# A change to a kernel

A Trainium2 kernel in Tile. Each change is traced through the code before it is run; then its result is given, and at the end why.

## The inputs

From the reference program:

~~~python
D_MODEL = 1024
BATCH = 1
SEQ = 1024
DEPTH = 1
GRID_W = 64
CTX_LEN = 256
MLSTM_HEADS = 4
MLSTM_DH = 128
MLSTM_W = MLSTM_HEADS * MLSTM_DH
MLSTM_CHUNK = 64
QK_CONV = 3
N_GATES = 4 * MLSTM_HEADS
ATTN_HEADS = 8
KV_HEADS = 2
ATTN_DH = 64
ATTN_W = ATTN_HEADS * ATTN_DH
KV_W = KV_HEADS * ATTN_DH
GQA_GROUP = ATTN_HEADS // KV_HEADS
WINDOW = 128
ATTN_BLOCK = 128
ROPE_BASE = 10000.0
ROPE_AXIS_PAIRS = ATTN_DH // 4
MIX_W = MLSTM_W + ATTN_W
IN_SPLITS = (2 * MLSTM_W, 3 * MLSTM_W, 4 * MLSTM_W, 4 * MLSTM_W + N_GATES,
             4 * MLSTM_W + N_GATES + ATTN_W, 4 * MLSTM_W + N_GATES + ATTN_W + KV_W)
IN_COLS = 4 * MLSTM_W + N_GATES + ATTN_W + 2 * KV_W
D_FF = 2816
FFN_CONV = 3
EPS = 1e-6
POOL_WINDOWS = (2, 4, 8, 16)
POOL_GROUP = D_MODEL // 8
POOL_WIDTH = len(POOL_WINDOWS) * POOL_GROUP
DIL_PAIRS = ((128, 1), (512, 4), (2048, 16))
DIL_HEADS_PER_GROUP = 4
DIL_HEADS = len(DIL_PAIRS) * DIL_HEADS_PER_GROUP
DIL_HEAD_DIM = 64
REL_BUCKETS = 32
def setup_inputs(seed=0):
    out = dict(first_inputs(seed))
    for name, value in second_inputs(seed + 1).items():
        if name != "x":
            out[name + "_2"] = value
    return out
def setup_inputs(seed=0):
    import zlib
    import numpy as np
    out = dict(_drawn_inputs(seed))
    spreads = {}
    factors = {'ctx': 2.746,
     'norm_mix': 8.0,
     'norm_ffn': 7.132,
     'qk_conv_b': 64.0,
     'mlstm_norm': 8.0,
     'attn_sink': 8.0,
     'ffn_conv_b': 8.0,
     'attn_norm_g_2': 4.157,
     'pool_scale_2': 6.547,
     's5_a_re_2': 64.0,
     's5_a_im_2': 28.352,
     's5_log_dt_2': 30.144,
     's5_b_re_2': 40.448,
     's5_b_im_2': 39.688,
     's5_c_re_2': 40.776,
     's5_c_im_2': 39.776,
     'ffn_norm_g_2': 13.094,
     'final_norm_g_2': 8.019,
     'rel_bias_2': 3.092}
    for name, (base, spread) in spreads.items():
        noise = np.random.default_rng([zlib.crc32(name.encode()), seed]).standard_normal(out[name].shape)
        drawn = base * np.exp(spread * noise) if base else spread * noise
        out[name] = jnp.asarray(drawn.astype(out[name].dtype))
    for name, factor in factors.items():
        out[name] = (out[name] * factor).astype(out[name].dtype)
    return out
~~~

## The kernel

This version passes the check below. Parts that the changes do not touch are left out, as marked.

~~~python
import math
from contextlib import ExitStack
import numpy as np
import concourse.bass as bass
import concourse.tile as tile
from concourse import mybir
F32 = mybir.dt.float32
F32R = mybir.dt.float32r
BF16 = mybir.dt.bfloat16
AF = mybir.ActivationFunctionType
ALU = mybir.AluOpType
AX = mybir.AxisListType
PSUM = bass.MemoryType.PSUM
DRAM = bass.MemoryType.DRAM
P = 128
D = 1024
T = 1024
KC = D // P
SLOT = 8 * 129
NCTX = 256
# ... lines 21 to 70 left out
    cos = np.zeros((P, T), np.float32)
    sin = np.zeros((P, T), np.float32)
    for p in range(P):
        d = p % 64
        ax, half, i = d // 32, (d % 32) // 16, d % 16
        ang = ((r if ax == 0 else c) * inv[i]).astype(np.float32)
        cos[p] = np.cos(ang)
        sin[p] = np.sin(ang) * (-1.0 if half == 0 else 1.0)
# ... lines 79 to 106 left out
def layout(i):
    A = {}
# ... lines 109 to 116 left out
    W = 512
    o = 0
    qm, km, vm, om = (w_in[:, j * W : (j + 1) * W] for j in range(4))
# ... lines 120 to 122 left out
    qa = w_in[:, o : o + 512]
    o += 512
    ka = w_in[:, o : o + 128]
    va = w_in[:, o + 128 : o + 256]
    A["w_tm"] = np.ascontiguousarray(np.concatenate([vm, va, gates], 1).reshape(KC, P, 656))
    perm = [h for j in range(4) for h in (j, j + 4)]
    qa = qa.reshape(D, 8, 64)[:, perm].reshape(D, 512)
    A["w_fm1"] = fm(np.concatenate([km, qm, om, qa, ka], 1))
    A["gate_b"] = np.ascontiguousarray(i["gate_b"].reshape(1, 16))
    cw = i["qk_conv_w"][0]
# ... lines 133 to 214 left out
class Kern:
    def __init__(self, ctx, tc, A, OUT, dbg):
        self.ctx, self.tc, self.nc, self.A, self.OUT, self.dbg = ctx, tc, tc.nc, A, OUT, dbg
        self.n = 0
# ... lines 219 to 225 stand in the diff
        self.dp = pool("dp", 1, space=DRAM)
    def nm(self, s):
        self.n += 1
        return f"{s}_{self.n}"
    def big(self, name="t", dt=F32):
        return self.slot(name, dt)[:, 0:T]
    def slot(self, name="t", dt=F32):
        return self.s4.tile([P, SLOT], dt, tag="s4", name=self.nm(name))
    def small(self, w, name="c", bufs=None):
        return self.sm.tile([P, w], F32, tag=f"sm{w}", name=self.nm(name), bufs=bufs or 4)
    def pmm(self):
        return self.mm.tile([P, T], F32, tag="mm", name=self.nm("mm"))
    def pax(self, w=512):
        return self.ax.tile([P, w], F32, tag="ax", name=self.nm("ax"))
    def c(self, name):
        o, w = CONST_W[name]
        return self.const[:, o : o + w]
    def smc(self, name, j):
        o, w = SM[name]
        return self.smalls[:, o + j : o + j + 1]
    def setup(self):
        nc, cp, A = self.nc, self.cp, self.A
# ... lines 248 to 254 left out
        self.identb = cp.tile([P, P], BF16, name="identb")
        nc.vector.tensor_copy(self.identb, self.c("ident"))
    def load_w(self, src, kw):
        nc = self.nc
        w = self.wp.tile([P, kw], F32, tag="w", name=self.nm("w"), bufs=3)
        nc.sync.dma_start(w, src)
        hi = self.wp.tile([P, kw], F32R, tag="wh", name=self.nm("wh"))
        lo = self.wp.tile([P, kw], F32R, tag="wl", name=self.nm("wl"))
        nc.scalar.activation(hi, w, AF.Copy)
        nc.vector.tensor_tensor(lo, w, hi.bitcast(F32), ALU.subtract)
        return hi, lo
    def gemm(self, hi, lo, targets, first=True, last=True, k0=0):
        nc = self.nc
        n = len(targets[0][1])
        for k in range(n):
            wh = hi[:, (k0 + k) * P : (k0 + k + 1) * P]
            wl = lo[:, (k0 + k) * P : (k0 + k + 1) * P]
            s = first and k == 0
            e = last and k == n - 1
            for ps, xh, xl in targets:
                nc.tensor.matmul(ps, lhsT=wh, rhs=xh[k], start=s, stop=False)
            for ps, xh, xl in targets:
                nc.tensor.matmul(ps, lhsT=wh, rhs=xl[k], start=False, stop=False)
            for ps, xh, xl in targets:
                nc.tensor.matmul(ps, lhsT=wl, rhs=xh[k], start=False, stop=e)
    def xtargets(self, ps, xh, xl):
        return [
            (ps[:, h * 512 : (h + 1) * 512], [t[:, h * 512 : (h + 1) * 512] for t in xh], [t[:, h * 512 : (h + 1) * 512] for t in xl])
            for h in range(2)
        ]
    def split(self, src, hi, lo, scale=None):
        nc = self.nc
        if scale is None:
            nc.scalar.activation(hi, src, AF.Copy)
            nc.vector.tensor_tensor(lo, src, hi.bitcast(F32), ALU.subtract)
        else:
            nc.scalar.activation(hi, src, AF.Copy, scale=scale)
            nc.vector.scalar_tensor_tensor(lo, src, scale, hi.bitcast(F32), ALU.mult, ALU.subtract)
# ... lines 293 to 301 left out
        for _ in range(3):
# ... lines 303 to 305 left out
    def sumsq(self, acc, x, first, g=None, w=T):
        nc = self.nc
        kw = {} if g is None else {"scale": g}
        if first:
            nc.scalar.activation(acc[:, :w], x, AF.Square, **kw)
        else:
            sq = self.big("sq")
            nc.scalar.activation(sq[:, :w], x, AF.Square, **kw)
            nc.vector.tensor_tensor(acc[:, :w], acc[:, :w], sq[:, :w], ALU.add)
# ... lines 315 to 317 left out
        ps = self.pax(2 * nb)
# ... lines 319 to 337 left out
    def rstd(self, acc, ntok):
        nc = self.nc
        nb = ntok // P
        v, y = self.small(nb, "v"), self.small(nb, "y")
        nc.vector.tensor_scalar(v, self.colsum(acc, ntok), 1.0 / D, EPS, ALU.mult, ALU.add)
        self.rsqrt(y, v, nb)
        return self.bcast(y, ntok)
# ... lines 345 to 356 left out
    def norm_split(self, x, r, g, s, hi, lo, w):
        nc = self.nc
        t = self.big("nt")
        nc.vector.tensor_tensor(t[:, :w], x, r, ALU.mult)
        h = self.big("nh")
        if s is None:
            nc.scalar.activation(h[:, :w], t[:, :w], AF.Copy, scale=g)
        else:
            nc.scalar.activation(h[:, :w], t[:, :w], AF.Identity, scale=g, bias=s)
        nc.scalar.activation(hi, h[:, :w], AF.Copy)
        nc.vector.tensor_tensor(lo, h[:, :w], hi.bitcast(F32), ALU.subtract)
# ... lines 368 to 380 stand in the diff
        nc.sync.dma_start(self.badaT, A["b_ada"])
        for a in (8, 32):
# ... lines 383 to 408 stand in the diff
            nc.sync.dma_start(
# ... lines 410 to 445 stand in the diff
        nc.vector.memset(G, 0.0)
        vx, va = [], []
        for b in range(5):
# ... lines 449 to 461 stand in the diff
            for b in range(10):
                ps = self.pax()
                pa = ps[:, :cw]
                for k in range(KC):
# ... lines 466 to 476 left out
                v = ep.tile([P, P], F32, tag="va", name=self.nm("va"), bufs=10)
# ... lines 478 to 480 left out
                for d, i in ((0, b), (1, ib)):
                    nc.vector.tensor_tensor(
                        G[:, :, d, i, :],
                        ps[:, 256 + 8 * d : 264 + 8 * d].rearrange("p (g h) -> p g h", g=2),
# ... lines 485 to 570 stand in the diff
            nc.sync.dma_start(t, A["xT"][m * P : (m + 1) * P, :])
            hi, lo = self.load_w(A["w_out"][m], D)
            ps = self.pmm()
            self.gemm(hi, lo, self.xtargets(ps, yh, yl))
            nc.vector.scalar_tensor_tensor(t, ps, self.adaT[:, 16 + m : 17 + m], t, ALU.mult, ALU.add)
            xs.append(t)
# ... lines 577 to 582 stand in the diff
        kx = [self.big("k0x"), self.big("k1x")]
        for v in range(2):
            nc.gpsimd.memset(kx[v], 0.0)
            nc.sync.dma_start(kx[v][64 * v : 64 * v + 64, :], kd[64 * v : 64 * v + 64, :])
        kc = (kc0, kc1)
        q = []
        for j in range(4):
# ... lines 590 to 599 stand in the diff
            W = nk * P
            tq = slice(n * P, (n + 1) * P)
            pv = self.pax()
            for v in range(2):
                mx, den = self.small(4, "mx"), self.small(4, "den")
                ss = []
                for j in range(4):
                    ps = self.pmm()
                    nc.tensor.matmul(ps[:, 0:256], lhsT=q[j][:, tq], rhs=kc[v], start=True, stop=True)
# ... lines 609 to 615 stand in the diff
                        mask = self.const[:, o : o + 768].rearrange("p (a c) -> p a c", a=2)[:, :, 0:256]
                        sw, pw = (t.rearrange("p (a c) -> p a c", a=2) for t in (sw, pw))
                    nc.vector.tensor_tensor_reduce(sw, pw, mask, 1.0, -3e38, ALU.add, ALU.max, mx[:, j : j + 1])
# ... lines 619 to 631 left out
                for k in range(nk):
# ... lines 633 to 635 left out
                    t = self.sm.tile([P, 512], F32, tag="it", name=self.nm("pt"), bufs=2)
                    if k % 2:
                        nc.vector.tensor_copy(t, pt)
                    else:
                        nc.scalar.activation(t, pt, AF.Copy)
# ... lines 641 to 649 stand in the diff
        nc.vector.scalar_tensor_tensor(y[:, 1:w], ps[:, 0 : w - 1], self.smc(wn + "0", j), y[:, 1:w], ALU.mult, ALU.add)
        nc.vector.scalar_tensor_tensor(y[:, 0 : w - 1], ps[:, 1:w], self.smc(wn + "2", j), y[:, 0 : w - 1], ALU.mult, ALU.add)
    def mlstm(self, ep, km, kc, qm, vx, so, G):
        nc = self.nc
        ID, ones = self.c("ident"), self.ones
        t128 = lambda n: ep.tile([P, P], F32, tag="t_" + n, name=self.nm(n))
# ... lines 656 to 658 left out
        e, lf = t128("br"), t128("lf")
# ... lines 660 to 666 left out
        b, cums = t128("b"), t128("cums")
# ... lines 668 to 688 left out
        pm = self.pax(64)
# ... lines 690 to 693 left out
        M = t128("M")
        nc.vector.tensor_tensor_scan(M, br, self.c("wmask")[:, 0:P], m0c, ALU.max, ALU.add)
        Mn = t128("Mn")
# ... lines 697 to 702 left out
        emt, wst, ast, m0b = t128("emt"), t128("wst"), t128("ast"), t128("m0b")
        nc.vector.tensor_tensor(emt, cums, q[:, 0:128], ALU.add)
        nc.scalar.activation(emt, emt, AF.Exp, scale=-1.0)
        nc.vector.tensor_copy(m0b, q[:, 128:256])
        nc.vector.tensor_tensor(wst, b, q[:, 256:384], ALU.subtract)
        nc.scalar.activation(wst, wst, AF.Exp)
# ... lines 709 to 727 stand in the diff
                nc.tensor.transpose(kT[n // 4][:, (n % 4) * P : (n % 4 + 1) * P], src, ID)
            kw = []
            for d in range(2):
                t = self.big("kw").rearrange("p (n e) -> p n e", n=8)
                tc_ = ep.tile([P, 2, P], F32, tag="kwc", name=self.nm("kwc"), bufs=2)
# ... lines 733 to 748 left out
            for d in range(2):
                S = self.slot("st").rearrange("p (n e) -> p n e", n=8)
                prev = None
                for i0 in range(0, 9, 3):
                    pp = self.pax()
# ... lines 754 to 757 left out
                    for i in range(i0, i0 + 3):
                        o = (i - i0) * 129
                        c = col(d, i, h)
                        if i == 0:
                            dst = ep.tile([P, 129], F32, tag="st0", name=self.nm("st0"), bufs=2)
                            nc.vector.tensor_copy(dst, pp[:, o : o + 129])
                        else:
                            dst = S[:, i - 1, :]
# ... lines 766 to 772 left out
            for half in range(2):
# ... lines 774 to 777 left out
                for d in range(2):
                    pd = self.pax()
                    for j in range(4):
                        c = col(d, blk(d, half * 4 + j + 2), h)
                        nc.tensor.matmul(
# ... lines 783 to 787 left out
                            skip_group_check=True,
                        )
                    it = self.sm.tile([P, 512], F32, tag="it", name=self.nm("it"), bufs=2)
                    dt = self.sm.tile([P, 512], F32, tag="dt", name=self.nm("dt"), bufs=2)
# ... lines 792 to 798 stand in the diff
                    sl = slice(half * 512, half * 512 + 512)
                    nc.vector.scalar_tensor_tensor(PT[d][:, sl], ps, sc, dt, ALU.mult, ALU.mult)
                    nc.vector.tensor_tensor(QI[d][:, sl], qm[h][:, sl], it, ALU.mult)
# ... lines 802 to 827 left out
                            nc.vector.scalar_tensor_tensor(t, o, r, t, ALU.mult, ALU.add)
# ... lines 829 to 835 stand in the diff
            nc.vector.tensor_reduce(out=v, in_=sq.rearrange("p (n e) -> p n e", n=8), op=ALU.add, axis=AX.X)
            nc.vector.tensor_scalar(v, v, 1.0 / 128, EPS, ALU.mult, ALU.add)
            y = self.small(8, "hy")
# ... lines 839 to 842 left out
            for half in range(2):
                pt = self.pax()
                for j in range(4):
                    n = half * 4 + j
# ... lines 847 to 857 stand in the diff
            for k in range(KC):
                self.sumsq(acc, xs[k], k == 0)
            r = self.rstd(acc, T)
            hh, hl = [], []
            for k in range(KC):
# ... lines 863 to 866 left out
            j0 = 0
            for pn in PIECES1:
                gh, gl = [], []
                for j in range(j0, j0 + pn):
# ... lines 871 to 874 left out
                    pv = self.pmm()
                    self.gemm(hi, lo, self.xtargets(pv, hh, hl))
                    y = tmp("y")
                    c = lambda i: cw[:, i * 22 + j : i * 22 + j + 1]
                    nc.scalar.activation(y, pa, AF.Identity, scale=c(1), bias=c(3))
                    nc.vector.scalar_tensor_tensor(y[:, 1:T], pa[:, 0 : T - 1], c(0), y[:, 1:T], ALU.mult, ALU.add)
# ... lines 881 to 887 stand in the diff
                for m in range(KC):
                    hi, lo = self.load_w(A["w_down"][m, :, j0 * P : (j0 + pn) * P], pn * P)
                    ps = self.pmm()
                    self.gemm(hi, lo, self.xtargets(ps, gh, gl))
                    nc.vector.scalar_tensor_tensor(xs[m], ps, self.adaT[:, 40 + m : 41 + m], xs[m], ALU.mult, ALU.add)
# ... lines 893 to 896 left out
    def block2_norm(self, xs):
        nc, A = self.nc, self.A
        acc, accg = self.big("acc"), self.big("accg")
# ... lines 900 to 905 left out
        self.xh, self.xl, self.xd = [], [], []
# ... lines 907 to 919 left out
    def tm_weights(self, src, cw):
        nc = self.nc
        wh, wl = [], []
        per = T // cw
# ... lines 924 to 938 left out
    def spill(self, name, t):
        d = self.dp.tile([P, T], F32, name=self.nm(name), tag=self.nm(name))
        self.nc.sync.dma_start(d, t)
        return d
    def stick(self):
        nc, tc, A = self.nc, self.tc, self.A
        out = []
        with tc.tile_pool(name="sb", bufs=1) as fp:
# ... lines 947 to 980 left out
            for h in range(4):
                q, k = qk[h]
                o = self.big("osb")
                for Q in range(2):
                    po = self.pax()
                    S = half("S")
# ... lines 987 to 1018 left out
    def dilated(self):
        nc, tc, A = self.nc, self.tc, self.A
        ID = self.c("ident")
        out = []
        with tc.tile_pool(name="dl", bufs=1) as fp:
# ... lines 1024 to 1031 left out
            for g, dil in enumerate((1, 4, 8)):
# ... lines 1033 to 1067 left out
                for m in range(4):
# ... lines 1069 to 1071 left out
                    pv = ps.rearrange("p (l s) -> p l s", s=dil)
# ... lines 1073 to 1088 left out
                nt = [self.big("num") for _ in range(2)]
                for n in range(8):
                    prev = n > 0 if g == 0 else (n % 2 == 1 if g == 1 else False)
# ... lines 1092 to 1098 stand in the diff
                        ps = self.pax()
                        for r in range(2):
# ... lines 1101 to 1111 left out
                    for c in range(c0, 256, P):
                        pp = self.pax()
# ... lines 1114 to 1121 left out
                    pv = self.pax(256)
# ... lines 1123 to 1188 left out
    def s5(self):
        nc, tc, A = self.nc, self.tc, self.A
        ID = self.c("ident")
        V, G = nc.vector, nc.gpsimd
        out = []
        with tc.tile_pool(name="s5", bufs=1) as fp:
# ... lines 1195 to 1313 left out
            for tau in range(8):
                ps = self.pax()
                self.tm_gemm(ps, lambda x: x[:, tau:T:8], wh, wl)
                for q in range(4):
                    nc.scalar.activation(X[q][:, :, tau, :], ps[:, q * P : (q + 1) * P].rearrange("p (g c) -> p g c", g=8), AF.Copy)
            db = self.big("db")[:, 0:512]
            nc.sync.dma_start(db, A["s5_d"][0].partition_broadcast(P))
            KD = self.dp.tile([32, 16, 240], F32, name=self.nm("KD"), tag="KD")
            zz = self.big("zz")
# ... lines 1323 to 1329 stand in the diff
                CL = fp.tile([P, 8, 9, 16], F32, tag="CL", name=self.nm("CL"))
                CT = fp.tile([P, 8, 9, 16], F32, tag="CT", name=self.nm("CT"))
                b4 = lambda x: x.unsqueeze(2).to_broadcast([P, 8, 9, 16])
                l4 = lambda x: x[:, gs, :].unsqueeze(3).to_broadcast([P, 8, 9, 16])
# ... lines 1334 to 1367 left out
                pc, pss, t8 = (fp.tile([P, 8, 1], F32, tag="ph" + n, name=self.nm("ph")) for n in "cst")
# ... lines 1369 to 1404 left out
                S = v8(self.big("S"))
# ... lines 1406 to 1428 left out
                Yg = self.big("Yg").rearrange("p (k f) -> p k f", k=8)
                nc.scalar.activation(Yg.rearrange("p k (g c) -> p g k c", g=8), Y, AF.Gelu_apprx_tanh)
# ... lines 1431 to 1441 stand in the diff
                ps = []
                for j in (m, 4 + m):
                    hi, lo = self.load_w(A["w_glu"][j], 512)
                    p = self.pmm()
# ... lines 1446 to 1454 left out
    def pool(self):
        nc, tc, A = self.nc, self.tc, self.A
        out = []
        with tc.tile_pool(name="po", bufs=1) as fp:
            rec = fp.tile([P, 16], F32, name="rec")
            nc.sync.dma_start(rec, A["pool_rec"])
            wp = fp.tile([P, 4, P], F32, name="pw")
            nc.sync.dma_start(wp, A["pool_w"].rearrange("g c d -> c g d"))
            for g in range(4):
                hi, lo = self.load_w(A["w_pool"][g], D)
                ps = self.pmm()
                self.gemm(hi, lo, self.xtargets(ps, self.xh, self.xl))
                u = self.big("u")
                nc.scalar.activation(u, ps, AF.Copy)
                s = u
                for e in range(g + 1):
                    k = 1 << e
                    n = self.big("ws")
                    nc.vector.tensor_tensor(n[:, k:T], s[:, k:T], s[:, 0 : T - k], ALU.add)
                    nc.vector.tensor_copy(n[:, 0:k], s[:, 0:k])
                    s = n
                w = 2 << g
                p = self.big("p")
                nc.vector.tensor_tensor(p[:, 0:w], s[:, 0:w], rec[:, 0:w], ALU.mult)
                nc.vector.tensor_tensor(p[:, 0:w], p[:, 0:w], u[:, 0:w], ALU.subtract)
                nc.vector.scalar_tensor_tensor(p[:, w:T], s[:, w:T], 1.0 / w, u[:, w:T], ALU.mult, ALU.subtract)
                py = self.pmm()
                for c in range(2):
                    nc.tensor.matmul(py[:, c * 512 : (c + 1) * 512], lhsT=wp[:, g, :], rhs=p[:, c * 512 : (c + 1) * 512], start=True, stop=True)
                y = self.big("yp")
                nc.scalar.activation(y, py, AF.Copy, scale=self.smc("pool_scale", g))
                self.dump(f"ypool{g}", y)
                out.append(self.spill("yp", y))
        return out
    def merge(self, ys):
        nc, tc, A = self.nc, self.tc, self.A
        mg = []
        for b in range(4):
            yh, yl = [], []
            for d in ys[b]:
# ... lines 1495 to 1497 left out
                self.split(t, hi, lo, scale=0.5 if b == 3 else None)
                yh.append(hi)
                yl.append(lo)
            for m in range(KC):
                hi, lo = self.load_w(A["w_gate"][b, m], D)
                pg = self.pmm()
                self.gemm(hi, lo, self.xtargets(pg, self.xh, self.xl))
                g = self.big("g")
                nc.scalar.activation(g, pg, AF.Tanh, scale=0.5)
                kw = len(yh) * P
                hi, lo = self.load_w(A[f"w_br{b}"][m], kw)
                pb = self.pmm()
                self.gemm(hi, lo, self.xtargets(pb, yh, yl))
                if b == 0:
                    t = self.big("mg")
                    nc.vector.scalar_tensor_tensor(t, g, 1.0, pb, ALU.add, ALU.mult)
                    mg.append(t)
                else:
                    nc.vector.scalar_tensor_tensor(g, g, 1.0, pb, ALU.add, ALU.mult)
                    nc.gpsimd.tensor_tensor(mg[m], mg[m], g, ALU.add)
        mh, ml = [], []
        for m in range(KC):
            self.dump(f"mg{m}", mg[m])
            hi, lo = self.big("mh", F32R), self.big("ml", F32R)
            self.split(mg[m], hi, lo, scale=0.5)
            mh.append(hi)
            ml.append(lo)
        xs = []
        for m in range(KC):
            t = self.big("x")
            nc.sync.dma_start(t, self.xd[m])
            hi, lo = self.load_w(A["w_out2"][m], D)
            ps = self.pmm()
            self.gemm(hi, lo, self.xtargets(ps, mh, ml))
# ... lines 1532 to 1535 left out
    def block2_ffn(self, xs):
        nc, tc, A = self.nc, self.tc, self.A
        acc = self.big("acc")
# ... lines 1539 to 1541 left out
        hh, hl = [], []
# ... lines 1543 to 1547 left out
        with tc.tile_pool(name="f2", bufs=1) as fp:
            j0 = 0
            for pn in PIECES1:
                gh, gl = [], []
                for j in range(j0, j0 + pn):
                    hi, lo = self.load_w(A["w_up2"][j], D)
                    pa = self.pmm()
                    self.gemm(hi, lo, self.xtargets(pa, hh, hl))
# ... lines 1556 to 1565 stand in the diff
                for m in range(KC):
                    hi, lo = self.load_w(A["w_down2"][m, :, j0 * P : (j0 + pn) * P], pn * P)
                    ps = self.pmm()
                    self.gemm(hi, lo, self.xtargets(ps, gh, gl))
                    nc.vector.tensor_tensor(xs[m], ps, xs[m], ALU.add)
                j0 += pn
        acc = self.big("acc")
# ... lines 1573 to 1578 left out
def build(nc, tc, A, OUT, dbg=None):
    with ExitStack() as ctx:
        K = Kern(ctx, tc, A, OUT, dbg)
        K.setup()
        xs = K.block1_mix()
        K.block1_ffn(xs)
        K.block2_norm(xs)
        ys = {}
        ys[2] = K.stick()
        ys[1] = K.dilated()
        ys[3] = K.s5()
        ys[0] = K.pool()
        xs = K.merge(ys)
        K.block2_ffn(xs)
def kernel(**inputs):
    import concourse.bacc as bacc
    from concourse.bass_utils import run_bass_kernel_spmd
    arrays = layout({n: np.asarray(v) for n, v in inputs.items()})
    nc = bacc.Bacc("TRN2", target_bir_lowering=False, num_devices=1)
    A, maps = {}, {}
    for n, a in arrays.items():
        maps[f"in_{n}_dram"] = a
        A[n] = nc.dram_tensor(f"in_{n}_dram", a.shape, mybir.dt.from_np(a.dtype), kind="ExternalInput").ap()
# ... lines 1602 to 1606 left out
~~~

## The check

Each version is built for the chip and then run in the instruction-level simulator with its race detector on. The run must end, and the outputs must be finite and agree with the reference within bounds. A version can fail by a data race, a semaphore race, a deadlock, NaN or inf, wrong values, a read of memory that it has not written, or a refusal by the build. The simulator fills memory that was never written with NaN and refuses most reads of bytes that still belong to an earlier tile. Tile gives a tile its slot at its first write; tiles of one tag take their slots in the order in which the code first writes them, while other ready work may be reordered; a deadlock over slots is found when the kernel is built.

## Change 1, to the kernel above

~~~diff
--- before.py
+++ after.py
@@ -219,7 +219,7 @@
         pool = lambda name, bufs, **k: ctx.enter_context(tc.tile_pool(name=name, bufs=bufs, **k))
         self.cp = pool("cp", 1)
         self.wp = pool("wp", 2)
-        self.s4 = pool("s4", 34)
+        self.s4 = pool("s4", 31)
         self.sm = pool("sm", 3)
         self.mm = pool("mm", 2, space=PSUM)
         self.ax = pool("ax", 4, space=PSUM)
@@ -368,13 +368,13 @@
     def dump(self, name, ap):
         if self.dbg and name in self.dbg:
             self.nc.sync.dma_start(self.dbg[name], ap)
-    def ada_setup(self):
+    def ada_setup(self, pp):
         nc, A = self.nc, self.A
         self.csil = []
         for n in ("c", "c_ctx"):
             t = self.big(n)
             nc.sync.dma_start(t, A[n].partition_broadcast(P) if A[n].ndim == 1 else A[n][0].partition_broadcast(P))
-            s = self.big(n + "s")
+            s = pp.tile([P, D], F32, name="csil") if n == "c" else self.big(n + "s")
             nc.scalar.activation(s, t, AF.Silu)
             self.csil.append(s)
         self.badaT = self.cp.tile([P, 48], F32, name="badaT")
@@ -383,26 +383,75 @@
             nc.vector.tensor_scalar(self.badaT[:, a : a + 8], self.badaT[:, a : a + 8], 1.0, None, ALU.add)
         self.adaT = self.cp.tile([P, 48], F32, name="adaT")
         self.adaC = self.cp.tile([P, 16], F32, name="adaC")
-    def ada_cols(self, mt, which):
+    def ada_cols(self, mt, ctx=False):
         nc = self.nc
         w = self.wp.tile([P, D], F32, tag="w", name=self.nm("wa"), bufs=3)
         nc.sync.dma_start(w, self.A["w_ada"][mt])
-        for i in which:
-            dst = (self.adaT, self.adaC)[i]
-            junk = self.sm.tile([P, D], BF16, tag="junk", name=self.nm("junk"), bufs=1)
-            nc.vector.tensor_tensor_reduce(
-                junk, w, self.csil[i], 1.0, self.badaT[:, mt : mt + 1], ALU.mult, ALU.add, dst[:, mt : mt + 1]
-            )
+        junk = self.sm.tile([P, D], BF16, tag="junk", name=self.nm("junk"), bufs=1)
+        nc.vector.tensor_tensor_reduce(
+            junk, w, self.csil[0], 1.0, self.badaT[:, mt : mt + 1], ALU.mult, ALU.add, self.adaT[:, mt : mt + 1]
+        )
+        if ctx:
+            t = self.big("wac")
+            nc.gpsimd.tensor_tensor(t, w, self.csil[1], ALU.mult)
+            s = self.small(1, "ac")
+            nc.scalar.activation(t, t, AF.Copy, accum_out=s)
+            nc.vector.tensor_tensor(self.adaC[:, mt : mt + 1], s, self.badaT[:, mt : mt + 1], ALU.add)
     def block1_mix(self):
         nc, tc, A = self.nc, self.tc, self.A
         ex = ExitStack()
         ep = ex.enter_context(tc.tile_pool(name="b1", bufs=1))
-        self.ada_setup()
+        ex2 = ExitStack()
+        pp = ex2.enter_context(tc.tile_pool(name="b1p", bufs=1))
         xs = []
         for k in range(KC):
             t = self.big("x")
             nc.sync.dma_start(t, A["xT"][k * P : (k + 1) * P, :])
             xs.append(t)
+        self.ada_setup(pp)
+        acc = self.big("acc")
+        for k in range(KC):
+            self.sumsq(acc, xs[k], k == 0)
+        rx = self.rstd(acc, T)
+        gmix = lambda t, k: nc.vector.tensor_tensor(t[:, 8 + k : 9 + k], t[:, 8 + k : 9 + k], self.smc("norm_mix", k), ALU.mult)
+        hh, hl = [], []
+        for k in range(KC):
+            self.ada_cols(k, True)
+            self.ada_cols(8 + k, True)
+            gmix(self.adaT, k)
+            hi, lo = self.big("hh", F32R), self.big("hl", F32R)
+            self.norm_split(xs[k], rx, self.adaT[:, 8 + k : 9 + k], self.adaT[:, k : k + 1], hi, lo, T)
+            hh.append(hi)
+            hl.append(lo)
+        spill = {}
+        cos, sin = self.big("cos"), self.big("sin")
+        def project(m, ch=None, cl=None):
+            hi, lo = self.load_w(A["w_fm1"][m], D)
+            ps = self.pmm()
+            tg = self.xtargets(ps, hh, hl)
+            pc = None
+            if ch:
+                pc = self.pax()[:, :NCTX]
+                tg.append((pc, ch, cl))
+            self.gemm(hi, lo, tg)
+            return ps, pc
+        def rope(ps):
+            s, r = self.big("ro"), self.big("rot")
+            nc.vector.stream_shuffle(r, ps, mask=[(j + 16) % 32 for j in range(32)])
+            nc.vector.tensor_tensor(s, ps, cos, ALU.mult)
+            nc.vector.tensor_tensor(r, r, sin, ALU.mult)
+            nc.vector.tensor_tensor(s, s, r, ALU.add)
+            return s
+        def silu_conv(y, ps, w, j):
+            self.conv3(y, ps, w, "cw", "cb", j)
+            nc.scalar.activation(y, y, AF.Silu)
+        for m in (8, 9, 10, 11):
+            ps, _ = project(m)
+            s = self.big("so")
+            nc.scalar.activation(s, ps, AF.Sigmoid)
+            spill[m] = self.spill("so", s)
+        nc.sync.dma_start(cos, A["rcos"])
+        nc.sync.dma_start(sin, A["rsin"])
         cx = []
         for j in range(2):
             t = self.big("cx")
@@ -410,36 +459,31 @@
                 t.rearrange("p (k t) -> p k t", k=4), A["ctxT"][j * 512 : (j + 1) * 512, :].rearrange("(k p) t -> p k t", p=P)
             )
             cx += [t[:, k * NCTX : (k + 1) * NCTX] for k in range(4)]
-        ax_, ac_ = self.big("ax"), self.big("ac")
+        ac = self.big("ac")
         for k in range(KC):
-            self.sumsq(ax_, xs[k], k == 0)
-        rx = self.rstd(ax_, T)
-        for k in range(KC):
-            self.sumsq(ac_, cx[k], k == 0, w=NCTX)
-        rc = self.rstd(ac_, NCTX)
-        for k in range(KC):
-            self.ada_cols(k, (0, 1))
-            self.ada_cols(8 + k, (0, 1))
-            for t in (self.adaT, self.adaC):
-                nc.vector.tensor_tensor(t[:, 8 + k : 9 + k], t[:, 8 + k : 9 + k], self.smc("norm_mix", k), ALU.mult)
-        self.dump("ada", self.adaT[:, 0:16])
-        hh, hl, ch, cl = [], [], [], []
+            self.sumsq(ac, cx[k], k == 0, w=NCTX)
+        rc = self.rstd(ac, NCTX)
+        ch, cl = [], []
         cht = [self.big("ch", F32R) for _ in range(2)]
         clt = [self.big("cl", F32R) for _ in range(2)]
         for k in range(KC):
-            hi, lo = self.big("hh", F32R), self.big("hl", F32R)
-            self.norm_split(xs[k], rx, self.adaT[:, 8 + k : 9 + k], self.adaT[:, k : k + 1], hi, lo, T)
-            hh.append(hi)
-            hl.append(lo)
+            gmix(self.adaC, k)
             sl = slice((k % 4) * NCTX, (k % 4 + 1) * NCTX)
             hi, lo = cht[k // 4][:, sl], clt[k // 4][:, sl]
             self.norm_split(cx[k], rc, self.adaC[:, 8 + k : 9 + k], self.adaC[:, k : k + 1], hi, lo, NCTX)
             ch.append(hi)
             cl.append(lo)
-        if self.dbg and "hx" in self.dbg:
-            for k in range(KC):
-                nc.sync.dma_start(self.dbg["hx"][k * P : (k + 1) * P], hh[k].bitcast(F32))
-                nc.sync.dma_start(self.dbg["hxl"][k * P : (k + 1) * P], hl[k].bitcast(F32))
+        for m in (12, 13, 14, 15):
+            ps, _ = project(m)
+            spill[m] = self.spill("qa", rope(ps))
+        kc0 = ep.tile([P, NCTX], F32, name="kc0")
+        kc1 = ep.tile([P, NCTX], F32, name="kc1")
+        nc.gpsimd.memset(kc0, 0.0)
+        nc.gpsimd.memset(kc1, 0.0)
+        ps, pc = project(16, ch, cl)
+        nc.scalar.activation(kc0[0:64, :], pc[0:64, :], AF.Copy)
+        nc.scalar.activation(kc1[64:128, :], pc[64:128, :], AF.Copy)
+        spill[16] = self.spill("ka", rope(ps))
         gb = ep.tile([P, 16], F32, name="gb")
         nc.sync.dma_start(gb, A["gate_b"][0].partition_broadcast(P))
         G = ep.tile([P, 2, 2, 16, 4], F32, name="G")
@@ -449,13 +493,13 @@
             t = self.slot("vx").rearrange("p (b h e) -> p b h e", b=2, h=4)
             nc.vector.memset(t[:, :, :, 128:129], 1.0)
             vx += [t[:, 0], t[:, 1]]
-        for c0, cw, per in ((0, 384, 2), (384, 272, 3)):
+        for c0, cw, per in ((384, 272, 3), (0, 384, 2)):
             wth, wtl = [], []
             for k0 in range(0, KC, per):
                 nk = min(per, KC - k0)
                 w = self.wp.tile([P, nk * cw], F32, tag="w", name=self.nm("wt"), bufs=3)
                 nc.sync.dma_start(w.rearrange("p (k c) -> p k c", k=nk), A["w_tm"][k0 : k0 + nk, :, c0 : c0 + cw].rearrange("k p c -> p k c"))
-                hi, lo = self.slot("wth", F32R)[:, : nk * cw], self.slot("wtl", F32R)[:, : nk * cw]
+                hi, lo = self.slot("wth", F32R)[:, : nk * cw], pp.tile([P, T], F32R, tag="wtl", name=self.nm("wtl"), bufs=4)[:, : nk * cw]
                 self.split(w, hi, lo)
                 wth += [hi[:, j * cw : (j + 1) * cw] for j in range(nk)]
                 wtl += [lo[:, j * cw : (j + 1) * cw] for j in range(nk)]
@@ -485,86 +529,33 @@
                         gb[:, 8 * d : 8 * d + 8].rearrange("p (g h) -> p g h", g=2),
                         ALU.add,
                     )
-        so, qd = [], []
-        cos, sin = self.big("cos"), self.big("sin")
-        nc.sync.dma_start(cos, A["rcos"])
-        nc.sync.dma_start(sin, A["rsin"])
-        kc0 = ep.tile([P, NCTX], F32, name="kc0")
-        kc1 = ep.tile([P, NCTX], F32, name="kc1")
-        nc.gpsimd.memset(kc0, 0.0)
-        nc.gpsimd.memset(kc1, 0.0)
-        for m in (16, 12, 13, 14, 15, 8, 9, 10, 11):
-            hi, lo = self.load_w(A["w_fm1"][m], D)
-            ps = self.pmm()
-            tg = self.xtargets(ps, hh, hl)
-            if m == 16:
-                pc = self.pax()
-                tg.append((pc[:, :NCTX], ch, cl))
-            self.gemm(hi, lo, tg)
-            s = self.big("so")
-            if m < 12:
-                nc.scalar.activation(s, ps, AF.Sigmoid)
-            else:
-                r = self.big("rot")
-                nc.vector.stream_shuffle(r, ps, mask=[(j + 16) % 32 for j in range(32)])
-                nc.vector.tensor_tensor(s, ps, cos, ALU.mult)
-                nc.vector.tensor_tensor(r, r, sin, ALU.mult)
-                nc.vector.tensor_tensor(s, s, r, ALU.add)
-            sd = self.dp.tile([P, T], F32, name=self.nm("sod"), tag=f"sod{m}")
-            nc.sync.dma_start(sd, s)
-            if m < 12:
-                so.append(sd)
-            elif m < 16:
-                qd.append(sd)
-            else:
-                kd = sd
-                nc.scalar.activation(kc0[0:64, :], pc[0:64, :NCTX], AF.Copy)
-                nc.scalar.activation(kc1[64:128, :], pc[64:128, :NCTX], AF.Copy)
-        for k in range(KC):
-            self.ada_cols(16 + k, (0,))
-            self.ada_cols(24 + k, (0,))
-            self.ada_cols(32 + k, (0,))
-            nc.vector.tensor_tensor(self.adaT[:, 32 + k : 33 + k], self.adaT[:, 32 + k : 33 + k], self.smc("norm_ffn", k), ALU.mult)
-            self.ada_cols(40 + k, (0,))
-        km, kc, qm = [], [], []
-        for m in range(8):
-            hi, lo = self.load_w(A["w_fm1"][m], D)
-            ps = self.pmm()
-            tg = self.xtargets(ps, hh, hl)
-            if m < 4:
-                pc = self.pax()
-                tg.append((pc[:, :NCTX], ch, cl))
-            self.gemm(hi, lo, tg)
-            j = m - 4 if m >= 4 else m + 4
-            y = self.big("qk")
-            self.conv3(y, ps, T, "cw", "cb", j)
-            nc.scalar.activation(y, y, AF.Silu)
-            if m < 4:
-                km.append(y)
-                y = ep.tile([P, NCTX], F32, tag="kc", name=self.nm("kc"), bufs=4)
-                self.conv3(y, pc, NCTX, "cw", "cb", j)
-                nc.scalar.activation(y, y, AF.Silu)
-                kc.append(y)
-            else:
-                qm.append(y)
+        later = list(range(16, 48))
+        km, qm, kc = [], [], []
         for h in range(4):
-            self.dump(f"km{h}", km[h])
-            self.dump(f"qm{h}", qm[h])
-        ym = self.mlstm(ep, km, kc, qm, vx, so, G)
-        for h in range(4):
-            if ym:
-                self.dump(f"ym{h}", ym[h])
+            for m in (h, 4 + h):
+                ps, pc = project(m, *((ch, cl) if m < 4 else ()))
+                y = self.big("qk")
+                j = m - 4 if m >= 4 else m + 4
+                silu_conv(y, ps, T, j)
+                (km if m < 4 else qm).append(self.spill("qk", y))
+                if m < 4:
+                    y = ep.tile([P, NCTX], F32, tag="kc", name=self.nm("kc"), bufs=4)
+                    silu_conv(y, pc, NCTX, j)
+                    kc.append(y)
+                for _ in range(4):
+                    c = later.pop(0)
+                    self.ada_cols(c)
+                    if 32 <= c < 40:
+                        nc.vector.tensor_tensor(self.adaT[:, c : c + 1], self.adaT[:, c : c + 1], self.smc("norm_ffn", c - 32), ALU.mult)
+        ex2.close()
+        mp = ex.enter_context(tc.tile_pool(name="b1m", bufs=1))
+        ym = self.mixers(mp, km, kc, qm, vx, [spill[m] for m in range(8, 12)], G, [spill[m] for m in range(12, 16)], spill[16], kc0, kc1, va)
         yh, yl = [], []
-        for h in range(4):
+        for t in ym:
             hi, lo = self.big("yh", F32R), self.big("yl", F32R)
-            self.split(ym[h], hi, lo)
+            self.split(t, hi, lo)
             yh.append(hi)
             yl.append(lo)
-        ah, al = self.window(ep, qd, kd, kc0, kc1, va)
-        for j in range(4):
-            self.dump(f"ya{j}", ah[j].bitcast(F32))
-        yh += ah
-        yl += al
         xs = []
         for m in range(KC):
             t = self.big("x")
@@ -577,6 +568,21 @@
             self.dump(f"x1{m}", t)
         ex.close()
         return xs
+    def mixers(self, ep, km, kc, qm, vx, so, G, qd, kd, kc0, kc1, va):
+        lstm = self.mlstm(ep, km, kc, qm, vx, so, G)
+        win = self.window(ep, qd, kd, kc0, kc1, va)
+        next(lstm)
+        next(win)
+        ym = []
+        for h in range(4):
+            ym.append(next(lstm))
+            self.dump(f"ym{h}", ym[h])
+            next(win)
+            next(win)
+        ya = next(win)
+        for j in range(4):
+            self.dump(f"ya{j}", ya[j])
+        return ym + ya
     def window(self, ep, qd, kd, kc0, kc1, va):
         nc, A = self.nc, self.A
         ID = self.c("ident")
@@ -590,10 +596,9 @@
             t = self.big("qa")
             nc.sync.dma_start(t, qd[j])
             q.append(t)
-        ah = [self.big("ah", F32R) for _ in range(4)]
-        al = [self.big("al", F32R) for _ in range(4)]
         sink = ep.tile([P, 8], F32, name="sink")
         nc.sync.dma_start(sink, A["sink"][0].partition_broadcast(P))
+        yield
         for n in range(8):
             lo_, hi_ = max(0, n - 1), min(8, n + 2)
             nk = 2 + hi_ - lo_
@@ -609,7 +614,7 @@
                     nc.tensor.matmul(ps[:, 256:512], lhsT=q[j][:, tq], rhs=kx[v][:, lo_ * P : (lo_ + 2) * P], start=True, stop=True)
                     if nk == 5:
                         nc.tensor.matmul(ps[:, 512:640], lhsT=q[j][:, tq], rhs=kx[v][:, (lo_ + 2) * P : hi_ * P], start=True, stop=True)
-                    s = self.slot("ws")[:, 0:640]
+                    s = ep.tile([P, 640], F32, tag="ws", name=self.nm("ws"), bufs=4)
                     sw, pw, mask = s[:, :W], ps[:, :W], self.c("wmask")[:, :W]
                     if n == 0:
                         o = CONST_W["wmask"][0]
@@ -641,9 +646,13 @@
                     vb = va[k] if k < 2 else va[2 + lo_ + k - 2]
                     nc.tensor.matmul(pv[64 * v : 64 * v + 64, :], lhsT=vb[:, 64 * v : 64 * v + 64], rhs=t, start=k == 0, stop=k == nk - 1)
             for j in range(4):
-                nc.scalar.activation(ah[j][:, tq], pv[:, j * P : (j + 1) * P], AF.Copy)
-                nc.vector.tensor_tensor(al[j][:, tq], pv[:, j * P : (j + 1) * P], ah[j][:, tq].bitcast(F32), ALU.subtract)
-        return ah, al
+                nc.scalar.activation(q[j][:, tq], pv[:, j * P : (j + 1) * P], AF.Copy)
+            yield
+        yield q
+    def gtile(self, fp, j):
+        if j < 3:
+            return fp.tile([P, T], F32R, tag="g", name=self.nm("g"), bufs=6)
+        return self.big("g", F32R)
     def conv3(self, y, ps, w, wn, bn, j):
         nc = self.nc
         nc.scalar.activation(y[:, :w], ps[:, :w], AF.Identity, scale=self.smc(wn + "1", j), bias=self.smc(bn, j))
@@ -709,19 +718,21 @@
         nc.vector.tensor_scalar(wst, wst, sc, None, ALU.mult)
         nc.vector.tensor_tensor(ast, m0b, q[:, 256:384], ALU.subtract)
         nc.scalar.activation(ast, ast, AF.Exp)
-        ym = []
         masks = []
         for n in ("mfwd", "mbwd"):
-            mk = ep.tile([P, 512], BF16, tag=n, name=self.nm(n))
-            nc.vector.tensor_copy(mk.rearrange("p (j t) -> p j t", j=4), self.c(n).unsqueeze(1).to_broadcast([P, 4, P]))
+            mk = ep.tile([P, P], BF16, tag=n, name=self.nm(n))
+            nc.vector.tensor_copy(mk, self.c(n))
             masks.append(mk)
-        for n_, t_ in (("b", b), ("lf", lf), ("cums", cums), ("M", M), ("Mn", Mn), ("wst", wst), ("ast", ast), ("m0b", m0b), ("emt", emt)):
-            self.dump("m_" + n_, t_)
-        if self.dbg and "m_stop" in self.dbg:
-            return []
+        yield
         blk = lambda d, i: (i if i < 2 else i) if d == 0 else (1 - i if i < 2 else 11 - i)
         col = lambda d, i, h: d * 64 + i * 4 + h
+        kmd, qmd = km, qm
+        km, qm = [], []
         for h in range(4):
+            for l, d in ((km, kmd), (qm, qmd)):
+                t = self.big("kq")
+                nc.sync.dma_start(t, d[h])
+                l.append(t)
             kT = [self.pax() for _ in range(3)]
             for n in range(10):
                 src = kc[h][:, n * P : (n + 1) * P] if n < 2 else km[h][:, (n - 2) * P : (n - 1) * P]
@@ -792,7 +803,7 @@
                     for j in range(4):
                         c = col(d, blk(d, half * 4 + j + 2), h)
                         nc.scalar.activation(it[:, j * P : (j + 1) * P], pd[:, j * P : (j + 1) * P], AF.Exp, bias=m0b[:, c : c + 1])
-                    nc.tensor.matmul(pd, lhsT=self.identb, rhs=masks[d], start=False, stop=True, skip_group_check=True)
+                    nc.tensor.matmul(pd, lhsT=self.identb, rhs=masks[d].unsqueeze(1).to_broadcast([P, 4, P]), start=False, stop=True, skip_group_check=True)
                     for j in range(4):
                         c = col(d, blk(d, half * 4 + j + 2), h)
                         nc.scalar.activation(dt[:, j * P : (j + 1) * P], pd[:, j * P : (j + 1) * P], AF.Exp, bias=b[:, c : c + 1])
@@ -829,7 +840,6 @@
             self.dump(f"hid{h}", hid)
             sg = self.big("sg")
             nc.sync.dma_start(sg, so[h])
-            ym.append(sg)
             sq = self.big("hsq")
             nc.scalar.activation(sq, hid, AF.Square)
             v = self.small(8, "hv")
@@ -847,11 +857,11 @@
                     nc.tensor.transpose(pt[:, j * P : (j + 1) * P], hid[:, n * P : (n + 1) * P], ID)
                 sl = slice(half * 512, half * 512 + 512)
                 nc.vector.scalar_tensor_tensor(sg[:, sl], pt, self.smc("mlstm_norm", h), sg[:, sl], ALU.mult, ALU.mult)
-        return ym
+            yield sg
     def block1_ffn(self, xs):
         nc, tc, A = self.nc, self.tc, self.A
         with tc.tile_pool(name="f1", bufs=1) as fp:
-            tmp = lambda n: fp.tile([P, T], F32, tag="tmp", name=self.nm(n), bufs=4)
+            tmp = lambda n: fp.tile([P, T], F32, tag="tmp", name=self.nm(n), bufs=2)
             cw = fp.tile([P, 4 * 22], F32, name="fcw")
             nc.sync.dma_start(cw, A["ffn_conv"])
             acc = self.big("acc")
@@ -881,7 +891,7 @@
                     nc.vector.scalar_tensor_tensor(y[:, 0 : T - 1], pa[:, 1:T], c(2), y[:, 0 : T - 1], ALU.mult, ALU.add)
                     nc.scalar.activation(y, y, AF.Gelu_apprx_tanh)
                     nc.vector.tensor_tensor(y, y, pv, ALU.mult)
-                    hi, lo = self.big("gh", F32R), self.big("gl", F32R)
+                    hi, lo = self.gtile(fp, j - j0), self.gtile(fp, j - j0)
                     self.split(y, hi, lo)
                     gh.append(hi)
                     gl.append(lo)
@@ -1092,7 +1102,7 @@
                     k0, c0 = ((n - 1) * P, 0) if prev else (n * P, P)
                     W = 256 - c0
                     sl = slice(n * P, (n + 1) * P)
-                    s4 = self.big("ds").rearrange("p (h c) -> p h c", h=4)
+                    s4 = fp.tile([P, 4, 256], F32, tag="ds", name=self.nm("ds"), bufs=2)
                     m4, d4 = mst[:, g, 0, :, n], mst[:, g, 1, :, n]
                     nm = self.small(4, "nm")
                     for j in range(2):
@@ -1323,7 +1333,7 @@
             G.memset(zz, 0.0)
             for j in range(4):
                 nc.sync.dma_start(KD.rearrange("g c k -> (g c) k")[j * 128 : (j + 1) * 128, 0:112], zz[:, 0:112])
-            yh, yl = [], []
+            yh, yl, y5d = [], [], []
             for q in range(4):
                 gs = slice(8 * q, 8 * q + 8)
                 v8 = lambda x: x.rearrange("p (g c) -> p g c", g=8)
@@ -1431,11 +1441,13 @@
                 pm = self.pmm()
                 for tau in range(8):
                     nc.tensor.transpose(pm[:, tau * P : (tau + 1) * P], Yg[:, tau, :], ID)
-                hi, lo = self.big("y5h", F32R), self.big("y5l", F32R)
-                nv = lambda x: x.rearrange("p (c k) -> p k c", k=8)
-                pv = pm.rearrange("p (k c) -> p k c", k=8)
-                nc.scalar.activation(nv(hi), pv, AF.Copy)
-                V.tensor_tensor(nv(lo), pv, nv(hi).bitcast(F32), ALU.subtract)
+                y5 = self.big("y5")
+                nc.scalar.activation(y5.rearrange("p (c k) -> p k c", k=8), pm.rearrange("p (k c) -> p k c", k=8), AF.Copy)
+                y5d.append(self.spill("y5", y5))
+            for d in y5d:
+                t, hi, lo = self.big("y5"), self.big("y5h", F32R), self.big("y5l", F32R)
+                nc.sync.dma_start(t, d)
+                self.split(t, hi, lo)
                 yh.append(hi)
                 yl.append(lo)
             for m in range(4):
@@ -1556,10 +1568,10 @@
                     hi, lo = self.load_w(A["w_up2"][22 + j], D)
                     pv = self.pmm()
                     self.gemm(hi, lo, self.xtargets(pv, hh, hl))
-                    y = fp.tile([P, T], F32, tag="tmp", name=self.nm("y"), bufs=4)
+                    y = fp.tile([P, T], F32, tag="tmp", name=self.nm("y"), bufs=2)
                     nc.scalar.activation(y, pa, AF.Silu)
                     nc.vector.tensor_tensor(y, y, pv, ALU.mult)
-                    hi, lo = self.big("gh", F32R), self.big("gl", F32R)
+                    hi, lo = self.gtile(fp, j - j0), self.gtile(fp, j - j0)
                     self.split(y, hi, lo)
                     gh.append(hi)
                     gl.append(lo)
~~~

### Trace

**Step 1. Inventory, in diff order.**
- `s4` goes from 34 to 31 slots of `SLOT` fp32 (8·129·4 = 4128 B).
- `ada_setup(pp)`: `csil[0]` moves to pool `b1p`.
- `ada_cols`: the context column is formed by a gpsimd multiply and a ScalarE `accum_out`.
- `block1_mix`: x is normalised first. Helpers `project`, `rope` and `silu_conv` appear, and results go through `self.spill`.
- Token-major weights: pass order is swapped and `wtl` goes to `b1p` (bufs=4).
- 32 late ada columns are interleaved with eight projections; `b1p` closes and `b1m` opens.
- `mixers` drives `mlstm` and `window` as generators. `window` writes its output over `q`, and `ws` gets its own tag (bufs=4).
- `mlstm`: masks shrink to [P,128] and are broadcast in the matmul; `km`/`qm` are reloaded per head.
- FFNs: `tmp` bufs 4→2, and `gtile` puts three hi/lo pairs in tag `g` (bufs=6).
- `dilated`: `ds` moves to `fp`. `s5`: `y5` is spilled, then reloaded and split.

**Step 2. Context ada columns.** `t = self.big("wac")` is written by gpsimd from SBUF operands `w` and `csil[1]`, which is legal. ScalarE then copies it with `accum_out=s`, and VectorE adds `badaT`. That equals the old reduce seeded with `badaT`. `gmix(self.adaC, k)` runs before `norm_split(cx[k]...)`, so the norm weight is not missed.

**Step 3. Late columns.** `later` holds 16..47, which is 32 entries. The loops pop 4·2·4 = 32. The first trip pops 16–19, a middle trip (h=2, first m) pops 32–35 with the `norm_ffn` factor, and the last pops 44–47. `csil[0]` is last read there, before `ex2.close()`.

**Step 4. Projection slots in block 1.** During the hh loop at k=7: one x, 16 hh/hl, ctx silu, rx and a few temporaries, about 22. With context normalisation: 16 + cos/sin 2 + cx 2 + ch/cl 4 + ac/rc + nt/nh, about 28. With weights: 16 + 4 + vx 5 + `wth`. The first pass has three `wth` (28 in all). The second has four, taking 31 while the first pass drains; its own steady need is 29. `wtl` widths are 816 and 768, within 1024. This part fits.

**Step 5. Does the swapped pass order lose data?** The passes cover columns 384..655 and 0..383, and write disjoint parts of `vx`, `va` and `G`. The `memset` of column 128 and of `G` comes before both. The deciding copies at 466–476 are left out; the printed ones show no order dependence.

**Step 6. Generator counts.** `window` yields once before its loop, eight times in it, then `yield q`. `mixers` calls `next(win)` 1 + 8 + 1 times. `mlstm` yields once, then four `sg`. The counts match, and the final `yield q` is reached after n=7.

**Step 7. Is `q` overwritten too early?** Block n reads `q[j][:, tq]` as `lhsT` for both v, then `nc.scalar.activation(q[j][:, tq], pv...)` writes the same columns. Block n+1 reads other columns, and the overlap within a block is a tracked write-after-read. `ws` needs four per v, all dead before the next v begins. Safe.

**Step 8. Mixer slots.** At h=3: vx 5, kx 2, q 4, ym 3, then kq 2, kw 2, st 2, PT/QI 4, hid, sg and hsq: about 27, though some creations are not printed. No overflow is demonstrated.

**Step 9. Mask matmul.** `rhs` becomes [P,4,128] bf16 with a zero middle step: 512 streamed columns into one bank, the same values as the old [P,512] copy. Dim 0 still supplies the partitions, as the Trainium skill's SBUF page requires. Whether the builder compares 2-D and 3-D free shapes is not visible.

**Step 10. FFN.** xs 8 + hh/hl 16 = 24. The old 34 slots left ten, so pieces were at most five wide. Now at most two pairs use `s4`: 28. `tmp` needs one `y` at a time. Fits.

**Step 11. s5.** `y5` holds the exact transposed fp32 values. `split` of the reload gives the same hi/lo pair, and the spill tags are unique.

**Step 12. Does `merge` fit in 31?** Its text is unchanged, so its need must be counted.
- `self.xh` and `self.xl`: KC=8 tiles each, [P,T]. They are read by `self.xtargets(pg, self.xh, self.xl)` for every b up to 3, so 16 stay held.
- b=0 takes `ys[0]` from `pool()`, which appends four tiles. Each gives one `hi` and one `lo`: 8 more, last read by `self.gemm(..., yh, yl)` at m=7.
- `t = self.big("mg")` adds one lasting tile per m, each read again at b=1.
- `g = self.big("g")` is written by Tanh before the `yh` gemm of the same m.

First trip m=0: 16+8+g = 25. Middle m=4: 16+8+4+1 = 29. At m=6: 16+8+6+1 = 31, exactly full. At m=7 the write of `g` needs 16+8+7+1 = 32.

**Step 13. Can a release arrive at m=7?** A slot would come from `yh`/`yl`, but their last reader is m=7's `pb` gemm, whose product is combined with `g` afterwards. Could that gemm run ahead of the tanh? `pg` and `pb` take the two `mm` buffers, so it might: it depends only on `yh`, `yl` and weights. If reordering permits this, m=7 of b=0 can escape. At b=3, however, the eight `mg` are all live. `s5` produces four outputs (`for m in range(4)`), so yh/yl are 8. The split of the last one needs at least 16+8+8 = 32 before any branch gemm can finish with the complete set. For m=0 of b=3 the `xh`, `xl`, `mg`, `yh` and `yl` tiles all have later readers, so nothing can be released. 32 > 31 on every order.

**Step 14. Are these tiles really in `s4`?** The creation lines at 907–919 and 1495–1497 are left out. `block2_norm` and `merge` open no pool in the printed text. Placing the 64 KiB of xh/xl in another persistent pool beside the old 140352 B of `s4` and 28672 B of `wp` would exceed the roughly 208 KiB usable. The old 34 also matches the merge's peak of 33 (32 + g). The inference is strong.

**Step 15. Weighing.** Block 1 and the FFNs appear to be fitted to 31 slots, while `merge` keeps 32 tiles live plus `g`. The scheduler would wait for a slot whose release depends on instructions behind that wait. The SBUF total cannot be formed from printed lines, and the broadcast mask operand is a smaller doubt. The forecast is a slot deadlock found at build, in `merge`.

Verdict before the run: it deadlocks (chance of passing: 10 in 100).

### Result

The version deadlocked.

~~~text
DeadlockException: Deadlock detected!
Tile mg_2679_16505 (needed by I-16506, InstTensorScalarPtr from kernel.py::1525) is waiting for a slot of tag 's4' of pool 's4' (bufs=31); all of that tag's slots are held by bh_2599_15855, bh_2602_15861, bh_2605_15867, bh_2608_15873, bl_2600_15856, bl_2603_15862, bl_2606_15868, bl_2609_15874, g_2674_16472, mg_2619_15965, mg_2629_16055, mg_2639_16145, mg_2649_16235, mg_2659_16325, mg_2669_16415, xh_1582_9798, xh_1586_9806, xh_1590_9814, xh_1594_9822, xh_1598_9830, xh_1602_9838, xh_1606_9846, xh_1610_9854, xl_1583_9799, xl_1587_9807, xl_1591_9815, xl_1595_9823, xl_1599_9831, xl_1603_9839, xl_16 [cut]
Tile mm_2688_16570 (needed by I-16571, InstMatmult from kernel.py::275) is waiting for a slot of tag 'mm' of pool 'mm' (bufs=2); all of that tag's slots are held by mm_2678_16480, mm_2683_16513.
Tile wh_2702_16668 (needed by I-16670, InstActivation from kernel.py::263) is waiting for a slot of tag 'wh' of pool 'wp' (bufs=2); all of that tag's slots are held by wh_2686_16566, wh_2697_16611.
Tile w_2714_16765 (needed by I-16766, InstDMACopy from kernel.py::260) is waiting for a slot of tag 'w' of pool 'wp' (bufs=3); all of that tag's slots are held by w_2701_16666, w_2705_16687, w_2710_16744.
If the tiles on a line above must be live at the same time, raise bufs= for their tag or give some of them another tag.
  line 1615, in kernel: with tile.TileContext(nc) as tc:
~~~

## Trying a fix

Step 12 found it. `mg_2679` is `mg[6]` of branch 0: sixteen `xh`/`xl`, eight `bh`/`bl`, six `mg` and `g_2674` fill 31 slots, though the message is cut within `xl`. The write needs `g`, so demand is 32. Later branches need up to 33. Lasting tiles must leave `s4`.

~~~diff
--- before.py
+++ after.py
@@ -1502,4 +1502,6 @@
         nc, tc, A = self.nc, self.tc, self.A
         mg = []
+        ex = ExitStack()
+        gp = ex.enter_context(tc.tile_pool(name="mgp", bufs=1))
         for b in range(4):
             yh, yl = [], []
@@ -1522,5 +1524,5 @@
                 self.gemm(hi, lo, self.xtargets(pb, yh, yl))
                 if b == 0:
-                    t = self.big("mg")
+                    t = gp.tile([P, T], F32, tag="mg", name=self.nm("mg"), bufs=4) if m < 4 else self.big("mg")
                     nc.vector.scalar_tensor_tensor(t, g, 1.0, pb, ALU.add, ALU.mult)
                     mg.append(t)
@@ -1535,4 +1537,5 @@
             mh.append(hi)
             ml.append(lo)
+        ex.close()
         xs = []
         for m in range(KC):
~~~

Four `mg` tiles leave `s4`, so the peak falls from 33 to 16 + 8 + 4 + 1 = 29 of 31. Their 16384 B stand in `mgp` only during `merge`, where no other scoped pool is printed open, and less than `f1` takes. The pool closes after the last `split`, before `f2` opens. Remaining risks are a fault hidden behind the deadlock, in `block2_ffn` or in the race check, and the SBUF total of the other scoped pools. Passing is likely. Chance of passing: 80 in 100.

The patched version passed the check.

The pass confirms that moving four `mg` tiles out of `s4` cures the slot deadlock, and that no second fault was hidden behind it; the patched version was not run on a chip. It keeps 31 slots and the rest of the change. It adds no dependency by hand, but where a tile of `mgp` lands on bytes that an earlier scoped pool used, its first write waits for the last use there. It gives up 16384 B of SBUF during `merge`. That four tiles is the smallest number that would do was not tested. The count of 33 for the later branches assumes at most four `yh`/`yl` pairs in each; how many outputs `dilated` gives stands in left-out lines.

## Why change 1 failed

A tile takes its slot at its first write, so an instruction's output must find a slot while its inputs still hold theirs. The rule comes from the check's description of Tile and the message bears it out. Before the change `merge` peaked at 16+8+8+1 = 33 slots, and `pool("s4", 34)` covered it although nothing in `merge` names that number.

On a chip. The build stops while the instructions are being ordered, so no program exists and nothing reaches a chip.

The trace in hindsight. The forecast was right. Step 12 decided it by listing the long-lived tiles, but it is false in "At m=6: 16+8+6+1 = 31, exactly full": `t` is written while `g` is live, so m=6 needs 32. Its write of `g` at m=7 is therefore not the first failure. With `t` counted, m=0 peaks at 26 and m=4 at 30. Step 13's escape by reordering at m=7 is not reached, and neither is its count of 32 at b=3.

Step 14 rested on left-out creation lines; the message's tile names settle it. Step 8 was a count with some creations not printed. The pass of the patched version settles Step 9's doubt about the broadcast mask, and Step 15's about the SBUF total, as far as the check goes.

To carry over. When a change lowers `bufs` of a shared tag, recount the unchanged functions that use it too, and count an instruction's output tile together with its still-live inputs, because the output takes its slot before the inputs are released.
